# Gated recurrent block with product-key expert layer and final RMS norm

A Trainium2 kernel in raw Bass, and a series of changes to it. Each change is traced through the code, then its result is given.

The kernel runs one layer over 128 prompt and 512 sample tokens: modulated normalisation, input projections, a gated recurrence beside a pooled branch, a merge, an expert layer and a closing normalisation. SP streams weights into the four-slot `raw` ring, ACT or Pool writes the high part `wHi`, Pool or Vector writes the remainder `wLo`, and PE multiplies the high and low parts into PSUM. Expert scores and values of the last 448 tokens go through dense products, while the first 192 tokens use rows that Pool gathers. Each engine has its own instruction stream, so counting semaphores such as `w_hi`, `prod_done`, `psum_free`, `sq_done` and `row_free` order every hand-over. At the end ACT squares `x2` into `hs`, Pool, Vector and PE sum the squares, and Vector scales `x2` into `hs` for the store to `yT`.

## The inputs

The reference program's inputs, by name, type and shape:

~~~text
x_prompt: float32 [1, 128, 1024]
x_sample: float32 [1, 512, 1024]
state_rglru: float32 [1, 1, 2, 1024]
c: float32 [1, 1024]
c_ctx: float32 [1024]
norm1_g: float32 [1, 1024]
norm2_g: float32 [1, 1024]
w_mod: float32 [1, 1024, 6144]
b_mod: float32 [1, 6144]
w_in: float32 [1, 1024, 4608]
conv_w: float32 [1, 4, 1024]
conv_b: float32 [1, 1024]
rg_wa: float32 [1, 2, 16, 64, 64]
rg_ba: float32 [1, 2, 1024]
rg_wx: float32 [1, 2, 16, 64, 64]
rg_bx: float32 [1, 2, 1024]
rg_lambda: float32 [1, 2, 1024]
w_up_rnn: float32 [1, 1024, 1024]
pool_w: float32 [1, 4, 128, 128]
pool_b: float32 [1, 512]
pool_scale: float32 [1, 512]
w_up_pool: float32 [1, 512, 1024]
w_o: float32 [1, 1024, 1024]
peer_wq: float32 [1, 1024, 2048]
peer_keys: float32 [1, 8, 2, 128, 128]
peer_u: float32 [1, 16384, 1024]
peer_v: float32 [1, 16384, 1024]
final_g: float32 [1024]
~~~

## The kernel

This version passes the check below. Parts that the changes do not touch are left out, as marked.

~~~python
import concourse.bass as bass
from concourse import mybir
D = 1024
KC = D // 128
TA, TB = 128, 512
T = TA + TB
HALF = T // 2
NT = T // 128
HEADS, TOPK, NKEY = 8, 16, 128
SLOTS = HEADS * TOPK
EPS = 1e-6
RAW, SPL, SBANKS = 4, 2, 2
GAP = 3
W = TA + GAP + TB + 1
WH = W // 2
PADX = 16
PW = PADX + TA + PADX + TB + PADX
BIG = -3.0e38
UR, VR = 8, 4
KS = 64
TD = TB - KS
C0 = TA + KS
U1, U2 = 64, 64
GB = TD // 8
G0 = U1 + 1
NG = SLOTS + KS * SLOTS // 128
D1 = 80
LAG = 2
CH, CK = 7, 5
PAIRS = 112
V_N1, V_N2, V_BMOD, V_CW, V_CB, V_BA, V_BX, V_LAM, V_PB, V_PS, V_FG, V_ST, V_END = (
    0, 8, 16, 64, 96, 104, 120, 136, 152, 156, 160, 168, 184)
NB = 112
NE = 128
B_U, B_V = NB, NB + NE
def products():
    out = [("xp", 0), ("yr", 0), ("xp", 1), ("yr", 1), ("xp", 2), ("gb", 0), ("xp", 3), ("gb", 1), ("xr", 0), ("xr", 1)]
    for m in range(KC):
        out += beside(m)
    out += [("ga", m) for m in range(2, 6)]
    for m in range(KC):
        out.append(("upr", m))
        if m + 6 < KC:
            out.append(("ga", m + 6))
    return out + [("wo", m) for m in range(KC)] + [("wq", m) for m in range(16)]
def beside(m):
    if m == 0:
        return [("xr", 2), ("ga", 0), ("ga", 1), ("upp", 0)]
    if m < 6:
        return [("xr", m + 2), ("yr", m + 1), ("gb", m + 1), ("upp", m)]
    return [("yr", 7), ("gb", 7)] if m == 6 else [("upp", 6), ("upp", 7)]
def late_rows(b):
    n, over = NG - D1, U2 - LAG
    return range(D1 + b * n // over, D1 + (b + 1) * n // over) if 0 <= b < over else ()
def late_dots(b):
    block = {n: c for c in range(U2) for n in late_rows(c)}
    return [n for n in block if b == (block[n] + 1 if n >= NG - 16 else min(block[n] + LAG, block[NG - 16] + 1))]
# ... lines 58 to 73 left out
G = {p: n for n, p in enumerate(products())}
POS = {p: n for n, p in enumerate(stream())}
TURN = {m: n for n, m in enumerate(list(range(16)) + [m for name, m in stream() if name == "mod" and m >= 16])}
# ... lines 77 to 82 left out
P_U = len(G)
P_V = P_U + NE
N_PAIR = P_U // 2
MODC = 416
def MODB(m):
    return 0 if 30 <= m < 40 else 1
S_H1, S_PB, S_A, S_MG, S_H2, S_END = 0, 8, 12, 20, 28, 36
def hold(eng, sem, value, settled):
    eng.wait_ge(sem, value)
    eng.sem_inc(settled, 1)
class Chain:
    def __init__(self, eng, sem, settled):
        self.eng, self.sem, self.settled, self.total, self.base, self.n, self.looping = eng, sem, settled, 0, 0, 0, False
    def enter(self, i, per):
        if not self.looping:
            self.total, self.looping = self.total + self.n, True
        self.base, self.n, self.per = i * per + self.total, 0, per
    def leave(self, times):
        assert self.n == self.per, (self.n, self.per)
        self.total += times * self.per
        self.base, self.n, self.looping = self.total, 0, False
    def link(self, ins):
        ins.then_inc(self.sem, 1)
        self.n += 1
    def wait(self):
        if isinstance(self.base, int):
            self.eng.wait_ge(self.sem, self.base + self.n)
        else:
            hold(self.eng, self.sem, self.base + self.n, self.settled)
    def step(self, ins):
        self.link(ins)
        self.wait()
def build(nc, xT, posT, cT, vecs_d, iota_d, invc_d, gw_d, pw_d, keys_d, wblk, ublk, u_tab, v_tab, ident_d, iota128_d, gel_d, gate_d, yT, st_out):
    f32, f32r, u32, bf16 = mybir.dt.float32, mybir.dt.float32r, mybir.dt.uint32, mybir.dt.bfloat16
    ALU, ACT, AX = mybir.AluOpType, mybir.ActivationFunctionType, mybir.AxisListType
    ds = bass.ds
    keep = []
    def sb(name, shape, dt=f32):
        g = nc.sbuf_tensor(name, shape, dt)
        t = g.__enter__()
        keep.append(g)
        return t
    def free_to(mark):
        while len(keep) > mark:
            keep.pop().__exit__(None, None, None)
    def sem(name):
        return nc.semaphore(name).__enter__()
# ... lines 130 to 215 left out
    CI = sb("CI", [128, 3, SLOTS], u32)
# ... lines 217 to 221 left out
    SC = sb("SC", [128, NT * SLOTS])
# ... lines 223 to 227 left out
    E = sb("E", [128, NG], u32)
# ... lines 229 to 238 left out
    P = [nc.psum_tensor(f"P{b}", [128, 2, 512], f32).__enter__() for b in range(4)]
# ... lines 240 to 246 left out
    def row(n):
        return rows[:, n, :] if n < VR else rowsX[:, n - VR, :]
# ... lines 249 to 268 left out
    def parts_of(m):
        return P[0 if m < 16 else 2 if m < 40 else 1][:, TURN[m] % 2, 0:128]
    def col(j):
        return vecs[:, j:j + 1]
    def vcol(j, n=1):
        return vecs[:, ds(j, n)]
    NSMALL = 5
    def used(eng, name, m):
        pos = POS[name, m]
        eng.wait_ge(raw_used[pos % RAW], pos // RAW)
    def evicted(eng, name, m):
        g = G[name, m]
        eng.wait_ge(psum_free[g % 2], g // 2 + 1)
    def multiplied(eng, name, m):
        eng.wait_ge(s["prod_done"], G[name, m] + 1)
# ... lines 284 to 293 left out
    def _(sp_):
        sp_.dma_start(cvec[:, :], cT).then_inc(s["c_ld"], 16)
        sp_.dma_start(vecs[:, :], vecs_d).then_inc(s["c_ld"], 16)
        sp_.dma_start(ident[:, :], ident_d).then_inc(s["c_ld"], 16)
        for n, (name, m) in enumerate(stream()):
# ... lines 299 to 329 left out
        def value_block(i, j):
            sp_.wait_ge(raw_used[j], i + B_V // RAW - 1)
            sp_.dma_start(raw[:, j, :], v_tab[ds(i * (RAW * 128) + j * 128, 128), :]).then_inc(raw_ld[j], 16)
        def gate_block(i, j):
            sp_.dma_start(gsr[:, j, :], gel_d[ds(i * 4 + j, 1), :, 0:TD].rearrange("a p n -> (a p) n")
                          ).then_inc(gs_ld[j], 16)
        def gate_rows(i, half, n):
            sp_.dma_start(gates4[half][:, :, :, :].rearrange("p c n t -> p c (n t)"),
                          gate_out[0:CK, :, ds(i * 8 + n, 4), :].rearrange("c p n t -> p c (n t)")).then_inc(gt_ld[half], 16)
# ... lines 339 to 366 left out
        sp_.wait_ge(s["x_pk"], 16)
        sp_.dma_start(x2[:, :, :], x_park).then_inc(s["x_up"], 16)
        with sp_.Fori(NE // 16, NE // 8) as i:
            eight_blocks(i)
        sp_.wait_ge(s["st_ready"], 1)
        sp_.dma_start(st_out, stfin[:, :, :]).then_inc(s["st_st"], 16)
        for k in range(0, KC, 2):
            sp_.wait_ge(s["y_ready"], k + 2)
            sp_.dma_start(yT[:, k:k + 2, :], hs[:, k:k + 2, :]).then_inc(s["y_st"], 16)
        sp_.wait_ge(s["st_st"], 16)
        sp_.wait_ge(s["y_st"], 16 * KC // 2)
    @block.gpsimd
    def _(pool):
        def high_of(name, m):
            g, n = G[name, m], POS[name, m]
            pool.wait_ge(raw_ld[n % RAW], n // RAW * 16 + 16)
            pool.tensor_copy(wHi[:, g % 2, :], raw[:, n % RAW, :]).then_inc(s["hi_first"], 1)
        def low_of(name, m):
            g, r, kk = G[name, m], POS[name, m] % RAW, 512 if name == "upp" else D
            if g < 2:
                pool.wait_ge(s["hi_first"], g + 1)
            else:
                pool.wait_ge(s["w_hi"], g + 1)
            if (name, m) == ("wq", 1):
                pool.wait_ge(s["sq_used"], 2 * KC)
            pool.tensor_tensor(wLo[:, g % 2, 0:kk], raw[:, r, 0:kk], wHi[:, g % 2, 0:kk].bitcast(f32),
                               ALU.subtract).then_inc(raw_used[r], 1)
        def low(i, per, n):
            pool.wait_ge(s["w_hi"], i * per + (P_U + n + 1))
            pool.tensor_tensor(wLo[:, n % 2, :], raw[:, n % 4, :], wHi[:, n % 2, :].bitcast(f32),
                               ALU.subtract).then_inc(raw_used[n % 4], 1)
        pool.wait_ge(s["sq_used"], KC)
        for name, m in products():
            if G[name, m] < 2:
                high_of(name, m)
            low_of(name, m)
        def indices(i, per, col, buf, at, n, count, last=True):
            pool.tensor_copy(Eg[:, buf, at:at + n], E[:, ds(col, n)]).then_inc(s["eg_ready"], 1)
            if last:
                hold(pool, s["eg_ready"], i * per + count, s["pool_held"])
        def gather(i, per, free, n, buf, at, tab):
            hold(pool, s["row_free"], i * per + free, s["pool_held"])
            pool.indirect_dma_start(out=row(n), out_offset=None, in_=tab,
                                    in_offset=bass.IndirectOffsetOnAxis(ap=Eg[:, buf, at:at + 1], axis=0)
                                    ).then_inc(row_ld[n], 16)
        for b in range(8):
            low(0, 0, b)
        pool.wait_ge(s["x_pk"], 16)
        pool.wait_ge(s["e_ready"], 1)
        pool.wait_ge(s["row_free"], UR)
        for b in range(8, U1):
            low(0, 0, b)
# ... lines 419 to 422 left out
        for b in range(U2):
            low(0, 0, U1 + b)
            for seq in late_rows(b):
                if seq == SLOTS:
                    pool.wait_ge(s["e_ready"], 2)
                if seq % 8 == 0:
                    indices(0, 0, seq, seq // 8 % 2, 0, 8, seq // 8 + 1)
                if seq < NG - 16:
                    gather(0, 0, seq + 1, seq % UR, seq // 8 % 2, seq % 8, u_tab)
                else:
                    gather(0, 0, seq + UR - VR + 1, seq % VR, seq // 8 % 2, seq % 8, u_tab)
        with pool.Fori(0, NE // 16) as i:
            for half in range(2):
                indices(i, 4, i * 16 + half * 8, half, 0, 8, 0, last=False)
                indices(i, 4, i * 8 + (SLOTS + half * 4), half, 8, 4, NG // 8 + half * 2 + 2)
                for g in range(8):
                    v = half * 12 + g + g // 2
                    gather(i, 24, NG + UR - VR + v + 1, v % VR, half, g, v_tab)
                    if g % 2 == 1:
                        gather(i, 24, NG + UR - VR + v + 2, (v + 1) % VR, half, 8 + g // 2, v_tab)
        for k in range(1, 5):
            pool.wait_ge(s["sq_done"], 2 * KC + k + 1)
            if k > 1:
                pool.wait_ge(s["pairs_ready"], k - 1)
            pool.tensor_tensor(hs[:, 0, C0:T], hs[:, 0, C0:T], hs[:, k, C0:T], ALU.add).then_inc(s["pairs_ready"], 1)
    @block.tensor
    def _(pe):
        def cols(t2, k, h):
            return t2[:, k, h * HALF:(h + 1) * HALF]
        def product(name, m, hi, lo, kk=KC, settled=None):
            g = G[name, m]
            used(pe, name, m)
            if g >= 2:
                pe.wait_ge(psum_free[g % 2], g // 2)
            for k in range(kk):
                st = (k == 0)
                if settled is not None:
                    pe.wait_ge(s["lo_ready"], settled + k + 1)
                for a, (w_, xs) in enumerate(((wHi, (hi, lo)), (wLo, (hi,)))):
                    for b, x_ in enumerate(xs):
                        for h in range(2):
                            last = nc.tensor.matmul(P[g % 2][:, h, 0:HALF], w_[:, g % 2, k * 128:(k + 1) * 128],
                                                    cols(x_, k, h), start=(st and a == 0 and b == 0),
                                                    stop=(k == kk - 1 and a == 1))
            last.then_inc(s["prod_done"], 1)
        def norm_sum(n):
            pe.wait_ge(s["sq_used"], (n + 1) * KC)
            for h in range(2):
                last = nc.tensor.matmul(P[2][:, h, 0:HALF], ones[:, :], rstd[:, h * HALF:(h + 1) * HALF],
                                        start=True, stop=True)
            last.then_inc(s["sum_done"], 1)
# ... lines 474 to 495 left out
        def modulation_turn(m):
            pe.wait_ge(s["same_ready"], 1)
            pe.wait_ge(s["mrow_ready"], TURN[m] + 1)
            nc.tensor.matmul(P[3][:, MODB(m), MODC + m * 2:MODC + m * 2 + 2], mrow[:, TURN[m] % 2, :], same[:, 0:2],
                             start=True, stop=True).then_inc(s["mod_tr"], 1)
        def pool_matmul(m):
            pe.wait_ge(s["pooled_ready"], m + 1)
            if m > 0:
                pe.wait_ge(s["py_ready"], m)
            for h in range(2):
                last = nc.tensor.matmul(P[2][:, h, 0:HALF], poolw[:, m, :], pooled[:, h * HALF:(h + 1) * HALF],
                                        start=True, stop=True)
            last.then_inc(s["poolmm_done"], 1)
        pe.wait_ge(s["ones_ready"], 1)
        for m in range(16):
            modulation_parts(m)
            if m:
                modulation_turn(m - 1)
            if m == 12:
                norm_sum(0)
        modulation_turn(15)
        product("xp", 0, hHi, hLo, settled=S_H1)
        product("yr", 0, hHi, hLo)
        pe.wait_ge(s["small_ld"], 16 * NSMALL)
        product("xp", 1, hHi, hLo)
        pool_matmul(0)
        product("yr", 1, hHi, hLo)
        product("xp", 2, hHi, hLo)
        pool_matmul(1)
        product("gb", 0, hHi, hLo)
        product("xp", 3, hHi, hLo)
        pool_matmul(2)
        product("gb", 1, hHi, hLo)
        product("xr", 0, hHi, hLo)
        pool_matmul(3)
        product("xr", 1, hHi, hLo)
        def gates(m, d):
            if d == 0:
                pe.wait_ge(s["conv_done"], m + 1)
            if m or d:
                pe.wait_ge(s["sig_done"], 2 * m + d)
            for kind in range(2):
                for h in range(2):
                    last = nc.tensor.matmul(P[2 + kind][:, h, 0:WH], gw[:, (d * 2 + kind) * 8 + m, :],
                                            xc[:, m % 2, h * WH:(h + 1) * WH], start=True, stop=True)
            last.then_inc(s["gates_done"], 1)
        for m in range(KC):
            gates(m, 0)
            for n, (name, b) in enumerate(beside(m)):
                if n == 1:
                    gates(m, 1)
                if name == "upp":
                    product(name, b, pbHi, pbLo, 4)
                else:
                    product(name, b, hHi, hLo)
        unturned = []
        def turn_parts():
            while unturned:
                modulation_turn(unturned.pop(0))
        def modulations(name, m):
            turn_parts()
            for n in after(name, m):
                modulation_parts(n)
                unturned.append(n)
        for m in range(2, 6):
            product("ga", m, hHi, hLo)
            if m == 2:
                pe.wait_ge(s["sig_done"], 2 * KC)
            modulations("ga", m)
        for m in range(KC):
            product("upr", m, aHi, aLo, settled=S_A if m == 0 else None)
            modulations("upr", m)
            if m + 6 < KC:
                product("ga", m + 6, hHi, hLo)
                modulations("ga", m + 6)
        for m in range(KC):
            product("wo", m, hHi, hLo, settled=S_MG if m == 0 else None)
            modulations("wo", m)
        pe.wait_ge(s["mod_read"], 1)
# ... lines 575 to 615 left out
        pe.wait_ge(psum_free[0], N_PAIR)
        def expert_scores(i, n0, j):
            h = (n0 + j) % 2
            pe.wait_ge(raw_used[(n0 + j) % 4], i + (B_U + n0 + j) // 4)
            pe.wait_ge(s["gel_free"], i * 4 + (n0 + j + 1))
            for k in range(KC):
                for a, (w_, xs) in enumerate(((wHi, (hHi, hLo)), (wLo, (hHi,)))):
# ... lines 623 to 655 left out
        def context_sums():
# ... lines 657 to 662 left out
            pe.wait_ge(s["same_ready"], 1)
            pe.wait_ge(s["x3_ready"], 3)
            for k in range(KC):
                last = nc.tensor.matmul(P[1][:, 0, k * KS:(k + 1) * KS], acc2[:, k * 128:(k + 1) * 128], sameK[:, :],
                                        start=True, stop=True)
            last.then_inc(s["accS_done"], 1)
        def last_norm():
            def sums(tile, src, first=False, final=False):
                c0 = last_tiles[tile][0]
                return nc.tensor.matmul(P[1][:, 1, 2 * tile:2 * tile + 2], src[:, c0:c0 + 128], ones[:, 0:2],
                                        start=first, stop=final)
            pe.wait_ge(s["x3_ready"], 4)
            for k in (5, 0, 6, 7):
                if k == 0:
                    pe.wait_ge(s["pairs_ready"], 4)
                else:
                    pe.wait_ge(s["sq_done"], 2 * KC + (k if k < 6 else k + 1) + 1)
                for tile in range(2, 6):
                    sums(tile, hs[:, k, :], first=(k == 5 and tile == 2))
            pe.wait_ge(s["ctx_sum"], 1)
            for tile in range(2):
                last = sums(tile, sq[:, 0, :], final=(tile == 1))
            last.then_inc(s["sum_done"], 1)
            pe.wait_ge(s["rinv_ready"], 1)
            for tile, (c0, skip) in enumerate(last_tiles):
                last = nc.tensor.matmul(rrow[:, c0 + skip:c0 + 128], rinv[:, tile, 0:1].broadcast_to([128, 128]),
                                        ident[:, skip:128], start=True, stop=True)
            last.then_inc(s["rrow_done"], 1)
        def values(i, j, first=False, final=False):
            pe.wait_ge(raw_used[j], i + B_V // 4)
            pe.wait_ge(s["wlo_ready"], i * 4 + (j + 1))
            for k in ((4, 5, 6, 7, 2, 3, 0, 1) if first else range(KC)):
                if first and k == 4:
                    pe.wait_ge(s["act_ready"], 1)
                if first and k == 2:
                    pe.wait_ge(s["bank_free"], 2 + 2 * GB)
                if first and k == 0:
                    pe.wait_ge(s["gel_free"], 2 + NE)
                for a, (w_, xs) in enumerate(((wHi, (wfHi, wfLo)), (wLo, (wfHi,)))):
# ... lines 702 to 720 left out
    def _(act):
        def actf(out, in_, f, **kw):
            return nc.scalar.activation(out, in_, f, **kw)
# ... lines 724 to 731 left out
        def mod_rows(name, m):
            for n in after(name, m):
                mod_row(n)
        def squares(n):
            for k in range(KC):
# ... lines 737 to 741 left out
                if c >= 2:
                    act.wait_ge(s["sq_used"], c - 1)
                actf(sq[:, k % 2, :], (x2 if n == 2 else x)[:, k, :], ACT.Square).then_inc(s["sq_done"], 1)
                if n == 0:
                    mod_row(4 + k)
        def split(g):
            name, m = products()[g]
            n, kk = POS[name, m], 512 if name == "upp" else D
            act.wait_ge(raw_ld[n % RAW], n // RAW * 16 + 16)
            if g >= 2:
                act.wait_ge(s["prod_done"], g - 1)
            actf(wHi[:, g % 2, 0:kk], raw[:, n % RAW, 0:kk], ACT.Copy).then_inc(s["w_hi"], 1)
        def w_hi(p, j, use, sl):
            act.wait_ge(raw_ld[j], use * 16 + 16)
            act.wait_ge(s["prod_done"], p - 1)
            actf(wHi[:, sl, :], raw[:, j, :], ACT.Copy).then_inc(s["w_hi"], 1)
        def his(n0, n, dst, src, ready, r0):
            with act.Fori(0, n) as k:
                act.wait_ge(ready, k + (r0 + 1))
                actf(dst[:, ds(k, 1), :], src[:, ds(k, 1), :], ACT.Copy).then_inc(s["hi_ready"], 1)
        def normed(n, scl, sh0):
# ... lines 763 to 769 left out
            for k in range(KC):
# ... lines 771 to 776 left out
                if k % 2 == 0:
                    act.wait_ge(s["hA_ready"], n * KC // 2 + k // 2 + 1)
                actf(hHi[:, k, :], hs[:, k, :], ACT.Copy).then_inc(s["hi_ready"], 1)
                if n and k < 2:
                    mod_row(46 + k)
# ... lines 782 to 796 left out
        def halves(t2):
            return t2.rearrange("p (h n) -> p h n", h=2)
        def xp_out(m):
            split(G["xp", m] + 2)
            multiplied(act, "xp", m)
            if m >= 1:
                act.wait_ge(s["pooled_ready"], m)
            pr = G["xp", m] % 2
            for (c0, c1, o) in ((0, TA, PADX), (TA, HALF, 2 * PADX), (HALF, T, 2 * PADX)):
                h = c0 // HALF
                last = actf(px[:, c0 + o:c1 + o], P[pr][:, h, c0 - h * HALF:c1 - h * HALF], ACT.Copy)
            last.then_inc(psum_free[pr], 1)
        def pooled_out(m):
            if m == 0:
                act.wait_ge(s["x_sv"], 16)
            else:
                act.wait_ge(s["lo_ready"], S_PB + m)
            act.wait_ge(s["poolmm_done"], m + 1)
            actf(halves(pyf[:, :]), P[2][:, :, 0:HALF], ACT.Identity,
                 scale=col(V_PS + m), bias=pbias[:, m:m + 1]).then_inc(s["py_ready"], 1)
            act.wait_ge(s["py_ready"], m + 1)
            actf(pbHi[:, m, :], pyf[:, :], ACT.Copy).then_inc(s["hi_ready"], 1)
        def xr_out(m):
            g = G["xr", m]
            split(g + 2)
            multiplied(act, "xr", m)
            if m >= 2:
                act.wait_ge(s["conv_done"], m - 1)
            for (c0, c1, o) in ((0, TA, 2), (TA, HALF, 2 + GAP), (HALF, T, 2 + GAP)):
                h = c0 // HALF
                last = actf(xrp[:, m % 2, c0 + o:c1 + o], P[g % 2][:, h, c0 - h * HALF:c1 - h * HALF], ACT.Copy)
            last.then_inc(psum_free[g % 2], 1)
        def yr_out(m):
            g = G["yr", m]
            split(g + 2)
            multiplied(act, "yr", m)
            if m >= 2:
                act.wait_ge(s["a_ready"], m - 1)
            actf(halves(gy[:, m % 2, :]), P[g % 2][:, :, 0:HALF], ACT.Gelu_apprx_tanh).then_inc(psum_free[g % 2], 1)
        def gb_out(m):
            g = G["gb", m]
            split(g + 2)
            multiplied(act, "gb", m)
            if m >= 2:
                act.wait_ge(s["tb_ready"], m - 1)
            actf(halves(sgb[:, m % 2, :]), P[g % 2][:, :, 0:HALF], ACT.Sigmoid).then_inc(psum_free[g % 2], 1)
        def upp_out(m):
            g = G["upp", m]
            split(g + 2)
            multiplied(act, "upp", m)
            actf(halves(tb[:, m, :]), P[g % 2][:, :, 0:HALF], ACT.Copy).then_inc(psum_free[g % 2], 1)
        def ga_out(m):
            g = G["ga", m]
            split(g + 2)
            multiplied(act, "ga", m)
            if m >= 6:
                act.wait_ge(s["merged_ready"], m - 5)
            actf(halves(sga[m]), P[g % 2][:, :, 0:HALF], ACT.Sigmoid).then_inc(psum_free[g % 2], 1)
        def out_of(name, m):
            {"xr": xr_out, "yr": yr_out, "gb": gb_out, "ga": ga_out, "upp": upp_out}[name](m)
        def sigs(m, d):
            act.wait_ge(s["gates_done"], 2 * m + d + 1)
            if m >= 1:
                act.wait_ge(s["dir_done"], 2 * (m - 1) + d + 1)
            actf(gr[d][:, :, :], P[2][:, :, 0:WH], ACT.Sigmoid, bias=col(V_BA + d * 8 + m)).then_inc(s["act_c"], 1)
            actf(gi[d][:, :, :], P[3][:, :, 0:WH], ACT.Sigmoid, bias=col(V_BX + d * 8 + m)).then_inc(s["sig_done"], 1)
        xp_out(0)
        yr_out(0)
        xp_out(1)
        pooled_out(0)
        yr_out(1)
        xp_out(2)
        pooled_out(1)
        gb_out(0)
        xp_out(3)
        pooled_out(2)
        gb_out(1)
        pooled_out(3)
        act.wait_ge(s["sp_ready"], 1)
        act.wait_ge(s["xpp_ready"], 2)
        xr_out(0)
        xr_out(1)
        for m in range(KC):
            sigs(m, 0)
            around = beside(m)
            out_of(*around[0])
            sigs(m, 1)
            act.wait_ge(s["act_c"], 1 + 4 * m + 2)
            for d in range(2):
                actf(gr[d][:, :, :], gr[d][:, :, :], ACT.Tanh, scale=sp4[:, d * 8 + m:d * 8 + m + 1]
                     ).then_inc(s["act_c"], 1)
            act.wait_ge(s["act_c"], 1 + 4 * m + 4)
            for d in range(2):
                actf(gs[d][:, :, :], gr[d][:, :, :], ACT.Sqrt).then_inc(s["gates_act"], 1)
            for name, b in around[1:]:
                out_of(name, b)
        for m in range(2, 6):
            ga_out(m)
            mod_rows("ga", m)
            if m == 4:
                act.wait_ge(s["a_ready"], KC)
                for k in range(KC):
                    actf(aHi[:, k, :], hs[:, k, :], ACT.Copy).then_inc(s["hi_ready"], 1)
        def merged_hi(k):
            act.wait_ge(s["merged_ready"], k + 1)
            actf(hHi[:, k, :], hs[:, k, :], ACT.Copy).then_inc(s["hi_ready"], 1)
        for m in range(KC):
            split(G["upr", m] + 2)
            mod_rows("upr", m)
            if m + 6 < KC:
# ... lines 907 to 925 left out
        def s_out(j):
            act.wait_ge(s["score_done"], j + 1)
            pr = 2 + j % 2
            S_ = score_of(j)
# ... lines 930 to 940 left out
        token_rows(0)
        for j in range(16):
            if j < 15:
                q_out(j + 1)
            if j == 0:
                token_rows(1)
            s_out(j)
        act.wait_ge(s["S_ready"], 16)
        actf(htokP, htok[:, :], ACT.Copy)
        actf(iota128P, iota128[:, :], ACT.Copy)
        actf(iotaP, iota16[:, :], ACT.Copy).then_inc(s["psum_in"], 1)
        def gelu_out(i, n0, j):
            h = (n0 + j) % 2
            jj = (n0 + j + 2) % 4
            w_hi(i * 4 + (P_U + n0 + j + 2), jj, i + ((B_U + n0 + j + 2) // 4), h)
            act.wait_ge(s["prod_done"], i * 4 + (P_U + n0 + j + 1))
            if not (isinstance(i, int) and i * 4 + n0 + j < 2):
                act.wait_ge(gel_st[h], i * 32 + (n0 + j) // 2 * 16)
            actf(gel[:, h, :], P[0][:, h, 0:TD], ACT.Gelu_apprx_tanh).then_inc(s["gel_free"], 1)
            act.wait_ge(s["gel_free"], i * 4 + (n0 + j + 3))
            act.dma_start(gel_d[ds(i * 4 + (n0 + j), 1), :, 0:TD].rearrange("a p n -> (a p) n"), gel[:, h, :]
                          ).then_inc(gel_st[h], 16)
        for j in range(4):
            gelu_out(0, 0, j)
        with act.Fori(1, U1 // 4 - 1) as i:
            for j in range(4):
                gelu_out(i, 0, j)
        act.wait_ge(s["scm_ready"], 1)
        actf(SC[:, :], SCm, ACT.Exp).then_inc(s["exp_ready"], 1)
        for j in range(4):
            gelu_out(U1 // 4 - 1, 0, j)
        def value_halves(i, j):
            if not (isinstance(i, int) and j < 2):
                w_hi(i * 4 + (P_V + j), j, i + B_V // 4, j % 2)
            act.wait_ge(s["wf_ready"], i * 4 + (j + 1))
            act.wait_ge(s["prod_done"], i * 4 + (P_V + j - 1))
            actf(wfHi[j % 2][:, :], wf[j % 2][:, :], ACT.Copy).then_inc(s["whi_ready"], 1)
        def weigh_pairs(ib, j):
            for q in range(2):
# ... lines 980 to 983 left out
                last.then_inc(s["oh_ready"], 1)
        def gate_block(ib, j, half, off, final=False):
            gelu_out(ib, G0, j)
            for q in range(2):
# ... lines 988 to 1022 left out
        for k in range(KC):
            if k == 6:
                act.wait_ge(s["ctx_ready"], 1)
                actf(hs[:, :, 0:C0], x2[:, :, 0:C0], ACT.Square).then_inc(s["sq_done"], 1)
            act.wait_ge(s["x3_ready"], k + 1)
            actf(hs[:, k, C0:T], x2[:, k, C0:T], ACT.Square).then_inc(s["sq_done"], 1)
        act.wait_ge(s["ms_ready"], 3)
        actf(rinv[:, :, :], rinv[:, :, :], ACT.Sqrt).then_inc(s["std_ready"], 1)
    @block.vector
    def _(dve):
        V = nc.vector
        ch = Chain(dve, s["dve_c"], s["dve_held"])
        def los(n0, n, dst, hi, src):
            with dve.Fori(0, n) as k:
                dve.wait_ge(s["hi_ready"], k + (n0 + 1))
                V.tensor_tensor(dst[:, ds(k, 1), :], src[:, ds(k, 1), :], hi[:, ds(k, 1), :].bitcast(f32),
                                ALU.subtract).then_inc(s["lo_ready"], 1)
# ... lines 1040 to 1045 left out
        def scale(dst, m_sc, vg, ready):
            for g in range(2):
                last = V.scalar_tensor_tensor(out=dst[:, :, g], in0=mod[:, m_sc:m_sc + KC, g], scalar=1.0,
                                              in1=vecs[:, vg:vg + KC], op0=ALU.add, op1=ALU.mult)
            last.then_inc(ready, 1)
        def square_sum(n, k):
            c = n * KC + k
            dve.wait_ge(s["sq_done"], c + 1)
            if k == 0:
                V.tensor_copy(rstd[:, :], sq[:, k % 2, :]).then_inc(s["sq_used"], 1)
            else:
                dve.wait_ge(s["sq_used"], c)
                V.tensor_tensor(rstd[:, :], rstd[:, :], sq[:, k % 2, :], ALU.add).then_inc(s["sq_used"], 1)
        def mean_square(n):
            dve.wait_ge(s["sum_done"], n + 1)
            V.tensor_scalar(rstd[:, :].rearrange("p (h n) -> p h n", h=2), P[2][:, :, 0:HALF], 1.0 / D, EPS,
                            ALU.mult, ALU.add).then_inc(s["ms_ready"], 1)
        def inv_std(n):
            dve.wait_ge(s["std_ready"], n + 1)
            ch.step(V.reciprocal(rstd[:, :], rstd[:, :]))
        def normed(n, scl, sh0, dst0):
            dve.wait_ge(s["mod_ready"], n + 1)
            for k in range(KC + 2):
                if k < KC:
                    V.tensor_tensor(hs[:, k, :], x[:, k, :], rstd[:, :], ALU.mult).then_inc(s["norm_t"], 1)
                if k <= KC and k % 2:
                    dve.wait_ge(s["norm_t"], n * KC + k)
# ... lines 1073 to 1121 left out
        def pooled_low(m):
            dve.wait_ge(s["hi_ready"], S_PB + m + 1)
            V.tensor_tensor(pbLo[:, m, :], pyf[:, :], pbHi[:, m, :].bitcast(f32), ALU.subtract
                            ).then_inc(s["lo_ready"], 1)
# ... lines 1126 to 1165 left out
        def flat(t3):
            return t3[:, :, :].rearrange("p h n -> p (h n)")
# ... lines 1168 to 1193 left out
        def pooled_gate(m):
            evicted(dve, "gb", m)
            evicted(dve, "upp", m)
            V.tensor_tensor(tb[:, m, :], tb[:, m, :], sgb[:, m % 2, :], ALU.mult).then_inc(s["tb_ready"], 1)
        conv(0)
        for m in range(KC):
# ... lines 1200 to 1208 left out
            evicted(dve, "yr", m)
            V.tensor_tensor(hs[:, m, :], hs[:, m, :], gy[:, m % 2, :], ALU.mult).then_inc(s["a_ready"], 1)
        dve.wait_ge(s["a_ready"], KC)
        los(S_A, KC, aLo, aHi, hs)
# ... lines 1213 to 1216 left out
        def merged_low(k):
            dve.wait_ge(s["hi_ready"], S_MG + k + 1)
            V.tensor_tensor(hLo[:, k, :], hs[:, k, :], hHi[:, k, :].bitcast(f32), ALU.subtract
                            ).then_inc(s["lo_ready"], 1)
        for m in range(KC):
# ... lines 1222 to 1226 left out
            evicted(dve, "upr", m)
            V.tensor_tensor(hs[:, m, :], hs[:, m, :], tb[:, m, :], ALU.add).then_inc(s["merged_ready"], 1)
            if m >= 3:
                merged_low(m - 3)
# ... lines 1231 to 1255 left out
        def scores_of(h, t, p):
            return score_of(2 * h + p)[:, t * NKEY:(t + 1) * NKEY]
        def place(h, t, k0):
            c = t * SLOTS + h * TOPK + k0
            return SC[:, c:c + 8]
# ... lines 1261 to 1309 left out
        def early_dots(n):
            for _ in range(min(n, dotted[1] - dotted[0])):
                dots(0, 0, dotted[0], htokP)
                dotted[0] += 1
# ... lines 1314 to 1402 left out
        def low(i, per, prod, n):
            dve.wait_ge(s["w_hi"], i * per + (prod + n + 1))
            V.tensor_tensor(wLo[:, n % 2, :], raw[:, n % 4, :], wHi[:, n % 2, :].bitcast(f32), ALU.subtract
                            ).then_inc(raw_used[n % 4], 1)
        def one_hots(b):
            for q in range(2):
                if b:
                    dve.wait_ge(s["gmm_done"], b * 2 + q - 1)
                c = C0 + b * 8 + q * 4
                V.tensor_tensor(pairs[:, q, :, :, :], iota128P.unsqueeze(1).unsqueeze(1).broadcast_to([128, 2, 4, 128]),
                                keysel[:, :, c:c + 4].unsqueeze(3).broadcast_to([128, 2, 4, 128]), ALU.is_equal
                                ).then_inc(s["oh_made"], 1)
        def late_dot(n):
            if n == SLOTS:
                dve.wait_ge(s["row_free"], UR + SLOTS)
                ch.step(V.tensor_copy(htokP, htok2[:, :]))
            dots(0, 0, n, htokP)
        dotted[1] = D1
        early_dots(6)
        for b in range(U2):
            if 0 <= U1 + b - G0 < GB:
                one_hots(U1 + b - G0)
            for n in late_dots(b):
                late_dot(n)
        dve.wait_ge(s["row_free"], NG + UR)
        dve.sem_inc(s["act_ready"], 1)
        dve.wait_ge(s["bank_free"], 2 + 2 * GB)
        def start_sums():
            V.memset(accB[:, :], 0.0)
            V.memset(acc2[:, :], 0.0)
            ch.link(V.memset(acc[:, :], 0.0))
        def row_weights():
            dve.wait_ge(s["gel_ready"], 1)
            V.tensor_tensor(wgt[:, SLOTS:NG], wgt[:, SLOTS:NG], SC2[:, :], ALU.mult)
            ch.step(V.tensor_tensor(wgt[:, 0:SLOTS], wgt[:, 0:SLOTS], SC[:, 0:SLOTS], ALU.mult))
# ... lines 1438 to 1442 left out
        def weighs(i, c):
            weigh(i, c + c // 2, acc if c % 2 == 0 else accB, wgt[:, ds(i * 16 + c, 1)])
            if c % 2 == 1:
                weigh(i, c + c // 2 + 1, acc2, wgt[:, ds(i * 8 + (SLOTS + c // 2), 1)])
        def expert_weights(i, final=False):
            for j in range(16):
                half = j // 4 % 2
# ... lines 1450 to 1481 left out
        def latent_out(k):
            dve.wait_ge(s["val_done"], k + 1)
            V.scalar_tensor_tensor(out=x2[:, k, C0:T], in0=P[k // 2][:, k % 2, 0:TD], scalar=mod[:, 40 + k, 1:2],
                                   in1=x2[:, k, C0:T], op0=ALU.mult, op1=ALU.add).then_inc(s["x3_ready"], 1)
        for k in range(6):
            latent_out(k)
        dve.wait_ge(s["accT_done"], 1)
        for k in range(KC):
            V.scalar_tensor_tensor(out=x2[:, k, 0:TA], in0=P[0][:, k // 4, (k % 4) * 128:(k % 4 + 1) * 128],
                                   scalar=mod[:, 40 + k, 0:1], in1=x2[:, k, 0:TA], op0=ALU.mult, op1=ALU.add)
        dve.wait_ge(s["accS_done"], 1)
        for k in range(KC):
            last = V.scalar_tensor_tensor(out=x2[:, k, TA:C0], in0=P[1][:, 0, k * KS:(k + 1) * KS],
                                          scalar=mod[:, 40 + k, 1:2], in1=x2[:, k, TA:C0], op0=ALU.mult, op1=ALU.add)
        last.then_inc(s["ctx_ready"], 1)
        for k in range(6, KC):
            latent_out(k)
        dve.wait_ge(s["sq_done"], 2 * KC + 7)
        ch.step(V.tensor_tensor(hs[:, 0:4, 0:C0], hs[:, 0:4, 0:C0], hs[:, 4:8, 0:C0], ALU.add))
        ch.step(V.tensor_tensor(hs[:, 0:2, 0:C0], hs[:, 0:2, 0:C0], hs[:, 2:4, 0:C0], ALU.add))
        V.tensor_tensor(sq[:, 0, 0:C0], hs[:, 0, 0:C0], hs[:, 1, 0:C0], ALU.add).then_inc(s["ctx_sum"], 1)
        dve.wait_ge(s["sum_done"], 3)
        V.tensor_scalar(rinv[:, :, :].rearrange("p t a -> p (t a)"), P[1][:, 1, 0:12], 1.0 / D, EPS,
                        ALU.mult, ALU.add).then_inc(s["ms_ready"], 1)
        dve.wait_ge(s["std_ready"], 3)
        V.reciprocal(rinv[:, :, :], rinv[:, :, :]).then_inc(s["rinv_ready"], 1)
        dve.wait_ge(s["rrow_done"], 1)
        for k in range(KC):
            V.scalar_tensor_tensor(out=hs[:, k, :], in0=x2[:, k, :], scalar=vecs[:, V_FG + k:V_FG + k + 1], in1=rrow,
                                   op0=ALU.mult, op1=ALU.mult).then_inc(s["y_ready"], 1)
    block.__exit__(None, None, None)
def layout(inputs):
    import numpy as np
    a = {k: np.asarray(v) for k, v in inputs.items()}
    c_ = np.ascontiguousarray
    def feat(v, n):
        return v.reshape(n, 128).T
    def blocks(w, order=None):
        K, M = w.shape
        b = w.reshape(K // 128, 128, M // 128, 128).transpose(2, 1, 0, 3).reshape(M // 128, 128, K)
        return b
    x_all = np.concatenate([a["x_prompt"][0], a["x_sample"][0]], 0)
    xT = x_all.T.reshape(KC, 128, T).transpose(1, 0, 2)
    nq, gridw = D // 4, 64
    omega = (1.0 / (np.float32(10000.0) ** (np.arange(nq, dtype=np.float32) / np.float32(nq)))).astype(np.float32)
    r = np.repeat(np.arange(TB // gridw, dtype=np.float32), gridw)
    cc = np.tile(np.arange(gridw, dtype=np.float32), TB // gridw)
    er, ec = r[:, None] * omega[None], cc[:, None] * omega[None]
    pos = np.concatenate([np.sin(er), np.cos(er), np.sin(ec), np.cos(ec)], -1).astype(np.float32)
    posT = pos.T.reshape(KC, 128, TB).transpose(1, 0, 2)
    cT = np.stack([feat(a["c_ctx"], KC), feat(a["c"][0], KC)], -1).reshape(128, 2 * KC)
    vecs = np.concatenate([feat(a["norm1_g"][0], 8), feat(a["norm2_g"][0], 8), feat(a["b_mod"][0], 48),
                           feat(a["conv_w"][0].reshape(-1), 32), feat(a["conv_b"][0], 8),
                           feat(a["rg_ba"][0].reshape(-1), 16), feat(a["rg_bx"][0].reshape(-1), 16),
                           feat(a["rg_lambda"][0].reshape(-1), 16), feat(a["pool_b"][0], 4),
                           feat(a["pool_scale"][0], 4), feat(a["final_g"], 8),
                           feat(a["state_rglru"][0, 0].reshape(-1), 16)], 1)
    iota = np.broadcast_to(np.arange(16, dtype=np.float32), (128, 16))
    t_all = []
    for L in (TA, TB):
        t = np.arange(L)
        t_all.append([np.minimum(t + w // 2, L) - np.maximum(t - w // 2, 0) for w in (2, 4, 8, 16)])
    cnt = np.concatenate([np.array(t_all[0]), np.array(t_all[1])], 1)
    invc = np.broadcast_to((1.0 / cnt).astype(np.float32)[None], (128, 4, T))
    gw = np.zeros((128, 2, 2, 8, 128), np.float32)
    for kind, name in enumerate(("rg_wa", "rg_wx")):
        w = a[name][0].reshape(2, 8, 2, 64, 64)
        for hh in range(2):
            gw[hh * 64:(hh + 1) * 64, :, kind, :, hh * 64:(hh + 1) * 64] = w[:, :, hh].transpose(2, 0, 1, 3)
    gw = gw.reshape(128, 32, 128)
    pw = a["pool_w"][0].transpose(1, 0, 2)
    keysT = a["peer_keys"][0].reshape(16, NKEY, 128).transpose(2, 0, 1)
    win, wmod = blocks(a["w_in"][0]), blocks(a["w_mod"][0])
    up_r, up_p = blocks(a["w_up_rnn"][0]), blocks(a["w_up_pool"][0])
    up_p = np.concatenate([up_p, np.zeros_like(up_p)], -1)
    mix = np.stack([win[20:28], up_r, win[28:36], up_p], 1)
    mix = np.stack([mix, wmod[16:48].reshape(8, 4, 128, D)], 2).reshape(64, 128, D)
    w_all = np.concatenate([wmod[0:16], win[16:20], win[0:8], win[8:16], mix, blocks(a["w_o"][0]),
                            blocks(a["peer_wq"][0])], 0)
    ub = blocks(a["peer_u"][0].T)
    out = dict(xT=xT, posT=posT, cT=cT, vecs=vecs, iota=iota, invc=invc, gw=gw, pw=pw, keysT=keysT, wblk=w_all, ublk=ub,
               u_tab=a["peer_u"][0], v_tab=a["peer_v"][0], ident=np.eye(128, dtype=np.float32),
               iota128=np.broadcast_to(np.arange(128, dtype=np.float32), (128, 128)))
    return {k: c_(v, dtype=np.float32) for k, v in out.items()}
def kernel(**inputs):
# ... lines 1567 to 1572 left out
    args = [nc.dram_tensor("in_" + n, a.shape, f32, kind="ExternalInput").ap() for n, a in arrays.items()]
    args.append(nc.dram_tensor("gel_scratch", (NE, 128, TB), f32, kind="Internal").ap())
    args.append(nc.dram_tensor("gate_scratch", (NE, 128, TB), f32, kind="Internal").ap())
    args.append(nc.dram_tensor("yT", (128, KC, T), f32, kind="ExternalOutput").ap())
    args.append(nc.dram_tensor("st", (128, 2, KC), f32, kind="ExternalOutput").ap())
# ... lines 1578 to 1583 left out
~~~

## The check

Each version is built for the chip and then run in the instruction-level simulator with its race detector on. The run must end, and the outputs must be finite and agree with the reference within bounds. A version can fail by a data race (a PSUM bank conflict among them), a semaphore race, a deadlock, NaN or inf, wrong values, a read of memory that it has not written, or a refusal by the build. The simulator fills memory that was never written with NaN and refuses most reads of bytes that still belong to an earlier tile.

## Change 1, to the kernel above

~~~diff
--- before.py
+++ after.py
@@ -34,7 +34,7 @@
 NE = 128
 B_U, B_V = NB, NB + NE
 def products():
-    out = [("xp", 0), ("yr", 0), ("xp", 1), ("yr", 1), ("xp", 2), ("gb", 0), ("xp", 3), ("gb", 1), ("xr", 0), ("xr", 1)]
+    out = [("xp", 0), ("yr", 0), ("xp", 1), ("xp", 2), ("yr", 1), ("xp", 3), ("gb", 0), ("xr", 0), ("gb", 1), ("xr", 1)]
     for m in range(KC):
         out += beside(m)
     out += [("ga", m) for m in range(2, 6)]
@@ -440,11 +440,9 @@
                     gather(i, 24, NG + UR - VR + v + 1, v % VR, half, g, v_tab)
                     if g % 2 == 1:
                         gather(i, 24, NG + UR - VR + v + 2, (v + 1) % VR, half, 8 + g // 2, v_tab)
-        for k in range(1, 5):
-            pool.wait_ge(s["sq_done"], 2 * KC + k + 1)
-            if k > 1:
-                pool.wait_ge(s["pairs_ready"], k - 1)
-            pool.tensor_tensor(hs[:, 0, C0:T], hs[:, 0, C0:T], hs[:, k, C0:T], ALU.add).then_inc(s["pairs_ready"], 1)
+        for k in (0, 2):
+            pool.wait_ge(s["sq_done"], 2 * KC + k + 2)
+            pool.tensor_tensor(hs[:, k, C0:T], hs[:, k, C0:T], hs[:, k + 1, C0:T], ALU.add).then_inc(s["pairs_ready"], 1)
     @block.tensor
     def _(pe):
         def cols(t2, k, h):
@@ -519,15 +517,15 @@
         pe.wait_ge(s["small_ld"], 16 * NSMALL)
         product("xp", 1, hHi, hLo)
         pool_matmul(0)
+        product("xp", 2, hHi, hLo)
         product("yr", 1, hHi, hLo)
-        product("xp", 2, hHi, hLo)
         pool_matmul(1)
+        product("xp", 3, hHi, hLo)
         product("gb", 0, hHi, hLo)
-        product("xp", 3, hHi, hLo)
         pool_matmul(2)
-        product("gb", 1, hHi, hLo)
         product("xr", 0, hHi, hLo)
         pool_matmul(3)
+        product("gb", 1, hHi, hLo)
         product("xr", 1, hHi, hLo)
         def gates(m, d):
             if d == 0:
@@ -542,12 +540,13 @@
         for m in range(KC):
             gates(m, 0)
             for n, (name, b) in enumerate(beside(m)):
-                if n == 1:
+                if n == 1 and m < KC - 1:
                     gates(m, 1)
                 if name == "upp":
                     product(name, b, pbHi, pbLo, 4)
                 else:
                     product(name, b, hHi, hLo)
+        gates(KC - 1, 1)
         unturned = []
         def turn_parts():
             while unturned:
@@ -672,13 +671,13 @@
                 return nc.tensor.matmul(P[1][:, 1, 2 * tile:2 * tile + 2], src[:, c0:c0 + 128], ones[:, 0:2],
                                         start=first, stop=final)
             pe.wait_ge(s["x3_ready"], 4)
-            for k in (5, 0, 6, 7):
-                if k == 0:
-                    pe.wait_ge(s["pairs_ready"], 4)
+            for k in (0, 2, 4, 5, 6, 7):
+                if k < 4:
+                    pe.wait_ge(s["pairs_ready"], k // 2 + 1)
                 else:
                     pe.wait_ge(s["sq_done"], 2 * KC + (k if k < 6 else k + 1) + 1)
                 for tile in range(2, 6):
-                    sums(tile, hs[:, k, :], first=(k == 5 and tile == 2))
+                    sums(tile, hs[:, k, :], first=(k == 0 and tile == 2))
             pe.wait_ge(s["ctx_sum"], 1)
             for tile in range(2):
                 last = sums(tile, sq[:, 0, :], final=(tile == 1))
@@ -816,9 +815,10 @@
                  scale=col(V_PS + m), bias=pbias[:, m:m + 1]).then_inc(s["py_ready"], 1)
             act.wait_ge(s["py_ready"], m + 1)
             actf(pbHi[:, m, :], pyf[:, :], ACT.Copy).then_inc(s["hi_ready"], 1)
-        def xr_out(m):
+        def xr_out(m, begun=False):
             g = G["xr", m]
-            split(g + 2)
+            if not begun:
+                split(g + 2)
             multiplied(act, "xr", m)
             if m >= 2:
                 act.wait_ge(s["conv_done"], m - 1)
@@ -826,9 +826,10 @@
                 h = c0 // HALF
                 last = actf(xrp[:, m % 2, c0 + o:c1 + o], P[g % 2][:, h, c0 - h * HALF:c1 - h * HALF], ACT.Copy)
             last.then_inc(psum_free[g % 2], 1)
-        def yr_out(m):
+        def yr_out(m, begun=False):
             g = G["yr", m]
-            split(g + 2)
+            if not begun:
+                split(g + 2)
             multiplied(act, "yr", m)
             if m >= 2:
                 act.wait_ge(s["a_ready"], m - 1)
@@ -879,7 +880,10 @@
         for m in range(KC):
             sigs(m, 0)
             around = beside(m)
-            out_of(*around[0])
+            if m == 6:
+                split(G[around[0]] + 2)
+            else:
+                out_of(*around[0])
             sigs(m, 1)
             act.wait_ge(s["act_c"], 1 + 4 * m + 2)
             for d in range(2):
@@ -888,6 +892,8 @@
             act.wait_ge(s["act_c"], 1 + 4 * m + 4)
             for d in range(2):
                 actf(gs[d][:, :, :], gr[d][:, :, :], ACT.Sqrt).then_inc(s["gates_act"], 1)
+            if m == 6:
+                yr_out(7, begun=True)
             for name, b in around[1:]:
                 out_of(name, b)
         for m in range(2, 6):
@@ -1497,9 +1503,7 @@
         for k in range(6, KC):
             latent_out(k)
         dve.wait_ge(s["sq_done"], 2 * KC + 7)
-        ch.step(V.tensor_tensor(hs[:, 0:4, 0:C0], hs[:, 0:4, 0:C0], hs[:, 4:8, 0:C0], ALU.add))
-        ch.step(V.tensor_tensor(hs[:, 0:2, 0:C0], hs[:, 0:2, 0:C0], hs[:, 2:4, 0:C0], ALU.add))
-        V.tensor_tensor(sq[:, 0, 0:C0], hs[:, 0, 0:C0], hs[:, 1, 0:C0], ALU.add).then_inc(s["ctx_sum"], 1)
+        V.tensor_reduce(sq[:, 0, 0:C0], hs[:, :, 0:C0].rearrange("p k c -> p c k"), AX.X, ALU.add).then_inc(s["ctx_sum"], 1)
         dve.wait_ge(s["sum_done"], 3)
         V.tensor_scalar(rinv[:, :, :].rearrange("p t a -> p (t a)"), P[1][:, 1, 0:12], 1.0 / D, EPS,
                         ALU.mult, ALU.add).then_inc(s["ms_ready"], 1)
~~~

The change reorders the early `products()` and PE calls, delays `gates(KC - 1, 1)` and `yr_out(7)`, and regroups the closing sums on Pool, PE and Vector. Two things are to be checked: whether ACT's `split` calls raise `w_hi` in the order in which `products()` numbers the weights, and whether `gates(KC - 1, 1)` and `sigs(7, 1)` can each run without waiting on the other's later work.

`products()` now numbers `("xp", 2)` as 3, `("yr", 1)` as 4 and `("xp", 3)` as 5. ACT still calls `xp_out(0)`, `yr_out(0)`, `xp_out(1)`, `yr_out(1)`, `xp_out(2)`, and each runs `split` on its own number plus 2, so the order is 2, 3, 4, 6, 5. Every call adds one to `w_hi`; since `low_of` waits `g + 1` and the first call is `split(2)`, two earlier counts must come from lines left out. Pool's `low_of` for weight 5 waits `w_hi` at 6, the count of the fourth call, which in the version it starts from was `split(5)`. Now it is `split(6)`, which fills `wHi[:, 0]` once `prod_done` is 5. Pool is released to read `wHi[:, 1]`, while `split(5)`, its writer, still stands behind the Gelu of `yr_out(1)`. Nothing orders that read after the write: a data race. `gb_out(0)` before `xp_out(3)` inverts 8 and 7 later.

`gates(KC - 1, 1)` waits `sig_done` 15, raised by `sigs(7, 0)`, and follows `("upp", 7)` on PE. That product's split and bank come from `gb_out(7)` at `m == 6`. `sigs(7, 1)` then waits `gates_done` 16, so no circle closes there.

Verdict: it fails with a data race.

Result: the version failed with a data race.

~~~text
RaceCondition: Single-core race (core 0)
READ(wHi) without proper synchronization with prior op WRITE(wHi) which is Activation instruction #63, but this READ is only synchronized with Activation instructions through #61.
Prior Instruction I-8148 : ACT Activation wait:S[prod_done]>=4 out=[dt.float32r@wHi_set+1024:[[2048, 128], [1, 1024]]] in=[dt.float32@raw_set+1024:[[4096, 128], [1, 1024]], 0, 1, 0] func=ActivationFunctionType.Copy  update:S[w_hi]++1
Current Instruction I-759 :  PL TensorTensor wait:S[w_hi]>=6 out=[dt.float32r@wLo_set+1024:[[2048, 128], [1, 1024]]] in=[dt.float32@raw_set+1024:[[4096, 128], [1, 1024]], dt.float32@wHi_set+1024:[[2048, 128], [1, 1024]]] op=AluOpType.subtract  update:S[raw_used1]++1
~~~

## Change 2, to the kernel above

~~~diff
--- before.py
+++ after.py
@@ -678,7 +678,7 @@
                 else:
                     pe.wait_ge(s["sq_done"], 2 * KC + (k if k < 6 else k + 1) + 1)
                 for tile in range(2, 6):
-                    sums(tile, hs[:, k, :], first=(k == 5 and tile == 2))
+                    sums(tile, hs[:, k, :], first=(k == 0 and tile == 2))
             pe.wait_ge(s["ctx_sum"], 1)
             for tile in range(2):
                 last = sums(tile, sq[:, 0, :], final=(tile == 1))
@@ -950,8 +950,8 @@
         actf(iota128P, iota128[:, :], ACT.Copy)
         actf(iotaP, iota16[:, :], ACT.Copy).then_inc(s["psum_in"], 1)
         def gelu_out(i, n0, j):
-            h = (n0 + j) % 2
-            jj = (n0 + j + 2) % 4
+            h = j % 2
+            jj = (j + 2) % 4
             w_hi(i * 4 + (P_U + n0 + j + 2), jj, i + ((B_U + n0 + j + 2) // 4), h)
             act.wait_ge(s["prod_done"], i * 4 + (P_U + n0 + j + 1))
             if not (isinstance(i, int) and i * 4 + n0 + j < 2):
~~~

The change moves the `first` flag in `last_norm` from block 5 to block 0, and computes `h` and `jj` in `gelu_out` from `j` without `n0`. Two things are to be checked: whether the matmul with `first` precedes every partial sum to be kept in its `P[1]` bank, and whether `h` and `jj` name the `gel` slot of block `n0 + j` and the `wHi` and `raw` slots of block `n0 + j + 2` for every `n0`.

`last_norm` takes blocks in the order 5, 0, 6, 7, all into bank `P[1][:, 1]`. With `first` at `k == 0`, block 5's four matmuls run without `start`, and block 0 on tile 2 then starts a group. The Trainium skill's page on PSUM says this clears the written bits of the whole bank, so block 0 overwrites tiles 2 to 5 and block 5's squares are lost. This fault lies in the closing norm, after the expert blocks.

`gelu_out` runs earlier and splits block `n0 + j + 2`. For `n0` 0 both forms agree, but `gate_block` passes `G0`, which is 65. At `i` 0 and `j` 0 block 67 belongs in `raw` slot 3 and `wHi` slot 1; the new `jj` is 2 and `h` is 0. The use number is (112 + 67) // 4 = 44, so ACT waits `raw_ld[2]` at 720, the load of block 66. Pool's `low` of block 66 raises `raw_used[2]`, which hands slot 2 back to SP for block 70, whose load makes `raw_ld[2]` 736. ACT's read of `raw[:, 2, :]` is unordered against that load: a data race.

Verdict: it fails with a data race.

Result: the version failed with a data race.

~~~text
RaceCondition: Single-core race (core 0)
READ(raw) without proper synchronization with prior op WRITE(raw) that updates raw_ld2 to 736, but this READ only waited on raw_ld2 >= 720. The prior op is SDMA packets on HWDGE queue of SP (qSPDynamicHW) engines 0,1,2,3,4,5,6,7,8,9,10,11,12,13,14,15 (#207 on engine 0).
Prior Instruction I-331 :  SP DMACopy out=[dt.float32@raw_set+2048:[[4096, 128], [1, 1024]], R64[SP_bcreg0_lo:SP_bcreg0_hi]] in=[dt.float32@in_ublk_set:R[SP_tmp_329][[1024, 128], [1, 1024]], R64[SP_bcreg0_lo:SP_bcreg0_hi]] queue=qSPDynamicHW mode=Copy oob_is_err=True cce_op=AluOpType.bypass single_packet=False ant_dge_precooked=True  update:S[raw_ld2]+=16
[cut]
~~~

## Change 3, to the kernel above

~~~diff
--- before.py
+++ after.py
@@ -672,9 +672,9 @@
                 return nc.tensor.matmul(P[1][:, 1, 2 * tile:2 * tile + 2], src[:, c0:c0 + 128], ones[:, 0:2],
                                         start=first, stop=final)
             pe.wait_ge(s["x3_ready"], 4)
-            for k in (5, 0, 6, 7):
-                if k == 0:
-                    pe.wait_ge(s["pairs_ready"], 4)
+            for k in (0, 2, 4, 5, 6, 7):
+                if k < 4:
+                    pe.wait_ge(s["pairs_ready"], k // 2 + 1)
                 else:
                     pe.wait_ge(s["sq_done"], 2 * KC + (k if k < 6 else k + 1) + 1)
                 for tile in range(2, 6):
~~~

The change makes `last_norm` on PE sum blocks 0, 2, 4, 5, 6 and 7 of `hs`, waiting on `pairs_ready` for the first two. Two things are to be checked: whether Pool's additions leave `hs[:, 0]` final at `pairs_ready` 1 and every square counted once, and whether the matmul with `first` comes before all other sums in its `P[1]` bank.

Pool's loop is untouched: `for k in range(1, 5)` adds block `k` into `hs[:, 0, C0:T]` and raises `pairs_ready` by one each time, so `hs[:, 0]` is final only at 4. PE now begins with `k` 0 and waits `pairs_ready` at `k // 2 + 1`, which is 1, the count of the addition for block 1. The addition for block 2 waits `sq_done` 19 and that same `pairs_ready` 1, then writes `hs[:, 0, C0:T]` again. PE's first matmul, tile 2 of block 0, reads those columns, and no wait puts it before or after Pool's second write. The two engines run their own streams, so this is a data race. Blocks 2 and 4 are also added by PE separately, although Pool adds them into block 0 as well.

The flag is still `first=(k == 5 and tile == 2)`, and block 5 is now fourth in the list. Its matmul clears the written bits of `P[1][:, 1]` after blocks 0, 2 and 4 were summed there, so their sums would be overwritten. That second fault comes after the unordered read of block 0.

Verdict: it fails with a data race.

Result: the version failed with a data race.

~~~text
RaceCondition: Single-core race (core 0)
READ(hs) without proper synchronization with prior op WRITE(hs) which is Pool instruction #653, but this READ is only synchronized with Pool instructions through #652.
Prior Instruction I-2414 :  PL TensorTensor wait:S[pairs_ready]>=1 out=[dt.float32@hs_set+192:[[5120, 128], [1, 448]]] in=[dt.float32@hs_set+192:[[5120, 128], [1, 448]], dt.float32@hs_set+1472:[[5120, 128], [1, 448]]] op=AluOpType.add  update:S[pairs_ready]++1
Current Instruction I-7970 :  PE Matmult wait:S[pairs_ready]>=1 out=[dt.float32@P1_set+516:[[1024, 128], [1, 2]]] in=[dt.float32@ones_set:[[128, 128], [1, 2]], dt.float32@hs_set+192:[[5120, 128], [1, 128]]] start_tensor_calc=False stop_tensor_calc=False tile_size=(128, 128) tile_position=(0, 0) 
~~~
